# A change to a kernel

A Trainium2 kernel in Tile. Each change is traced through the code before it is run; then its result is given, and at the end why.

## The inputs

From the reference program:

~~~python
D_MODEL = 1024
BATCH = 1
SEQ = 512
DEPTH = 4
DEC_BATCH = 1
DEC_SEQ = 64
PAST_LEN = 256
CHUNK = 64
N_MIXERS = 3
N_A = (DEPTH + 2) // 3
N_B = (DEPTH + 1) // 3
N_C = DEPTH // 3
NORM_EPS = 1e-6
NEG_INF = -1e30
A_HEADS = 8
A_HEAD_DIM = D_MODEL // A_HEADS
A_WIDTH = A_HEADS * A_HEAD_DIM
A_BAND_CHUNKS = 9
A_REACH = (A_BAND_CHUNKS - 1) * CHUNK
A_REL_CLIP = 128
B_HEADS = 16
B_KV_HEADS = 4
B_HEAD_DIM = D_MODEL // B_HEADS
B_GROUP = B_HEADS // B_KV_HEADS
B_WIDTH = B_HEADS * B_HEAD_DIM
B_KV_WIDTH = B_KV_HEADS * B_HEAD_DIM
B_WINDOW = 128
B_BAND_CHUNKS = B_WINDOW // CHUNK + 1
B_REACH = B_WINDOW
C_HEADS = 16
C_NOPE = 64
C_ROPE = 32
C_QK = C_NOPE + C_ROPE
C_V = 64
C_Q_LORA = 512
C_KV_LORA = 256
C_WIDTH = C_HEADS * C_V
C_QBLOCK = 128
ROPE_THETA = 10000.0
kernel_name = 'hybrid_stream_encoder_step'
~~~

The reference program's inputs, by name, type and shape:

~~~text
x_prompt: float32 [1, 512, 1024]
x_sample: float32 [1, 64, 1024]
cache_a_k: float32 [2, 1, 256, 8, 128]
cache_a_v: float32 [2, 1, 256, 8, 128]
cache_b_k: float32 [1, 1, 128, 4, 64]
cache_b_v: float32 [1, 1, 128, 4, 64]
cache_c_kv: float32 [1, 1, 256, 256]
cache_c_kr: float32 [1, 1, 256, 32]
a_norm: float32 [2, 1024]
a_w_in: float32 [2, 1024, 4096]
a_q_norm: float32 [2, 128]
a_k_norm: float32 [2, 128]
a_rel_bias: float32 [2, 8, 257]
a_w_out: float32 [2, 1024, 1024]
b_norm: float32 [1, 1024]
b_w_in: float32 [1, 1024, 2560]
b_q_norm: float32 [1, 64]
b_k_norm: float32 [1, 64]
b_sinks: float32 [1, 16]
b_w_out: float32 [1, 1024, 1024]
c_norm: float32 [1, 1024]
c_w_in: float32 [1, 1024, 1824]
c_q_a_norm: float32 [1, 512]
c_w_qb: float32 [1, 512, 1536]
c_kv_a_norm: float32 [1, 256]
c_w_kvb: float32 [1, 256, 2048]
c_q_norm: float32 [1, 96]
c_k_norm: float32 [1, 96]
c_w_out: float32 [1, 1024, 1024]
~~~

## The kernel

This version passes the check below. Parts that the changes do not touch are left out, as marked.

~~~python
from contextlib import ExitStack
import numpy as np
import concourse.bass as bass
import concourse.tile as tile
from concourse import mybir
from concourse._compat import with_exitstack
F32 = mybir.dt.float32
F32R = mybir.dt.float32r
BF16 = mybir.dt.bfloat16
I32 = mybir.dt.int32
AF = mybir.ActivationFunctionType
ALU = mybir.AluOpType
AX = mybir.AxisListType.X
PSUM = bass.MemoryType.PSUM
D = 1024
KD = 8
SEQ = 512
DEC = 64
TOK = SEQ + DEC
PAST = 256
EPS = 1e-6
NEG = -1e30
WS = 4
QB = 4
QSB = 3
GP = {0: [2], 1: [3], 2: [4], 4: [5], 7: [6]}
POST = (6, 7)
CT = (7,)
WB = 8
BQ = 2
TT = [(0, 128), (128, 128), (256, 128), (384, 128), (512, 64)]
HALF = TOK // 2
WT = 2 * TOK + DEC
@with_exitstack
def encoder_step(ctx: ExitStack, tc: tile.TileContext, I, O):
    nc = tc.nc
    V, S, G, PE = nc.vector, nc.scalar, nc.gpsimd, nc.tensor
    ld = nc.sync.dma_start
    const = ctx.enter_context(tc.tile_pool(name="const", bufs=1))
    big = ctx.enter_context(tc.tile_pool(name="big", bufs=1))
    ogp = ctx.enter_context(tc.tile_pool(name="ogp", bufs=1))
    wp = ctx.enter_context(tc.tile_pool(name="wp", bufs=WB))
    work = ctx.enter_context(tc.tile_pool(name="work", bufs=2))
    tiny = ctx.enter_context(tc.tile_pool(name="tiny", bufs=6))
    ps = ctx.enter_context(tc.tile_pool(name="ps", bufs=2, space=PSUM))
    def sb(n, tag, bufs=None, dt=F32, pool=work):
        return pool.tile([128, n], dt, tag=tag, name=tag, bufs=bufs)
    def ps_mm():
        return ps.tile([128, 512], F32, tag="mm", name="mm", bufs=3)
    def ps_any(i):
        return ps_mm() if i % 5 < 3 else ps_s()
    def ps_s():
        return ps.tile([128, 512], F32, tag="s", name="s", bufs=2)
    def ps_t():
        return ps.tile([128, 512], F32, tag="t", name="t", bufs=2)
    def ps_o():
        return ps.tile([128, 512], F32, tag="o", name="o", bufs=1)
    def v3(ap, n):
        return ap.rearrange("p (a b) -> p a b", b=n)
    def v4(ap, m, n):
        return ap.rearrange("p (a b c) -> p a b c", b=m, c=n)
    def bc(ap, *shape):
        return ap.to_broadcast(list(shape))
    ident = sb(128, "ident", pool=const)
    flip = sb(128, "flip", pool=const)
    flip2 = sb(128, "flip2", pool=const)
    par = sb(32, "par", pool=const)
    der = sb(32, "der", pool=const)
    mhalf = sb(1, "mhalf", pool=const)
    V.memset(mhalf, -0.5)
    half = [sb(512, f"half{i}", pool=const) for i in range(2)]
    exz = sb(512, "exz", pool=const)
    for z in half:
        G.memset(z[DEC:], 0.0)
    G.memset(exz, 0.0)
    turn = [0]
    def rows_of(tn):
        if tn == 128:
            return sb(512, "qs", QSB)
        turn[0] ^= 1
        return half[turn[0]]
    ones = sb(128, "ones", pool=const)
    V.memset(ones, 1.0)
    rb = sb(TOK, "rb", pool=const)
    rr = sb(5, "rr", pool=const)
    ep = sb(5, "ep", pool=const)
    late = [None]
    weng = [V]
    def load_x(pool, src):
        xs = []
        for k in range(KD):
            xk = sb(TOK, f"x{k}", pool=pool)
            late[0] = ld(xk, src[128 * k : 128 * k + 128, :]).ins
            xs.append(xk)
        return xs
    def rstd(ss, tn, n, inv, t=None):
        r = sb(n, "nv", pool=tiny)[:tn]
        e = EPS if t is None else ep[:tn, t : t + 1]
        for lo, hi, f in inv if isinstance(inv, list) else [(0, n, inv)]:
            V.tensor_scalar(out=r[:, lo:hi], in0=ss[:, lo:hi], scalar1=f, scalar2=e, op0=ALU.mult, op1=ALU.add)
        G.tensor_tensor(out=r, in0=r, in1=bc(mhalf[:tn], tn, n), op=ALU.pow)
        return r
    def split(h, l, src, eng=None):
        S.activation(h, src, AF.Copy)
        (eng or G).tensor_tensor(out=l, in0=src, in1=h.bitcast(F32), op=ALU.subtract)
    def load_w(srcs, n, inner=None):
        w = sb(512, "ws", WS, pool=wp)
        c = 0
        for s in srcs:
            if inner:
                ld(v3(w[:, :n], inner), s)
            else:
                m = s.shape[-1]
                ld(w[:, c : c + m], s)
                c += m
        h = sb(512, "wh", dt=F32R, pool=wp)
        l = sb(512, "wl", dt=F32R, pool=wp)
        split(h[:, :n], l[:, :n], w[:, :n], weng[0])
        return h, l
    def load_chunk(w, cols, kn=KD):
        n = sum(c[1] for c in cols)
        return [load_w([w[128 * k : 128 * k + 128, c0 : c0 + cn] for c0, cn in cols], n) for k in range(kn)]
    def load_packed(w, c0, n):
        step = 512 // n
        pieces = []
        for k in range(0, KD, step):
            src = w[128 * k : 128 * (k + step), c0 : c0 + n].rearrange("(a p) c -> p a c", p=128)
            h, l = load_w([src], 512, n)
            pieces += [(h[:, n * i : n * i + n], l[:, n * i : n * i + n]) for i in range(step)]
        return pieces
    def lo_at(t0, nh):
        return nh if t0 == nh - DEC else nh + DEC + t0
    def mm_tok(xT, nh, t0, tn, pieces, n, p=None, c0=0, w0=0):
        p = p or ps_mm()
        last = len(pieces) - 1
        out = p[:, c0 : c0 + n]
        ws = slice(w0, w0 + n)
        for i, (h, l) in enumerate(pieces):
            if tn == 128:
                xh = xT[:, i, t0 : t0 + tn]
                xl = xT[:, i, nh + DEC + t0 : nh + DEC + t0 + tn]
                PE.matmul(out, xh, h[:, ws], start=(i == 0), stop=False)
                PE.matmul(out, xh, l[:, ws], start=False, stop=False)
                PE.matmul(out, xl, h[:, ws], start=False, stop=(i == last))
            else:
                xs = xT[:, i, nh - DEC : nh + DEC]
                PE.matmul(out, xs, h[:, ws], start=(i == 0), stop=False)
                PE.matmul(out, xs, l[:, ws], start=False, stop=(i == last))
        if tn == 128:
            return out
        lo = sb(512, "hl", 1)[:64, :n]
        S.activation(lo, out[64:128], AF.Copy)
        V.tensor_tensor(out=lo, in0=out[0:64], in1=lo, op=ALU.add)
        return lo
    def tr(out, in_, perm=None):
        PE.transpose(out, in_, perm or ident)
    def pairs_of(tn, n, w, op):
        qs = rows_of(tn) if tn == 128 else sb(512, "qs", QSB)
        pt = v3(ps_t()[:, : n * tn], tn)
        if tn == 128:
            op(v3(qs[:, : n * w], w), slice(0, n))
        else:
            for e in range(2):
                op(v3(qs[64 * e : 64 * e + 64, : n * w // 2], w), slice(e, n, 2))
        return qs, pt, 128 // tn
    def hl_evac(dst_h, dst_l, src):
        S.activation(dst_h, src, AF.Copy)
        V.tensor_tensor(out=dst_l, in0=src, in1=dst_h.bitcast(F32), op=ALU.subtract)
    def new_acc(pool):
        acc = sb(5 * 128, "acc", pool=pool)
        V.memset(acc[:, TOK:], 1.0)
        return acc
    def feed(k, xk, g, xT, pool, eng, acc):
        S.activation(xT[:, k, :TOK], xk, AF.Copy, scale=g[:, k : k + 1])
        V.scalar_tensor_tensor(out=xT[:, k, TOK + DEC :], in0=xk, scalar=g[:, k : k + 1], in1=xT[:, k, :TOK].bitcast(F32),
                               op0=ALU.mult, op1=ALU.subtract)
        S.activation(xT[:, k, TOK : TOK + DEC], xT[:, k, 2 * TOK :].bitcast(F32), AF.Copy)
        if k == 0:
            S.activation(acc[:, :TOK], xk, AF.Square, scale=1.0 / 32)
        else:
            sq = sb(TOK, "xsq", 2, pool=pool)
            S.activation(sq, xk, AF.Square, scale=1.0 / 32)
            eng.tensor_tensor(out=acc[:, :TOK], in0=acc[:, :TOK], in1=sq, op=ALU.add)
    def stats(pool, acc):
        pt = ps_t()
        for t in range(5):
            PE.matmul(pt[:, 2 * t : 2 * t + 2], acc[:, 128 * t : 128 * t + 128], ones[:, 0:2], start=True, stop=True)
        ve = sb(5, "ve", pool=tiny)
        V.tensor_scalar(out=ve, in0=v3(pt[:, :10], 2)[:, :, 0], scalar1=EPS, scalar2=None, op0=ALU.add)
        end = V.tensor_scalar(out=ep, in0=ve, scalar1=EPS, scalar2=None, op0=ALU.mult)
        G.tensor_tensor(out=rr, in0=ve, in1=bc(mhalf, 128, 5), op=ALU.pow)
        return end.ins
    def spread():
        for (a, b, ts) in ((0, SEQ, range(4)), (SEQ, TOK, (4,))):
            dg = sb(512, "ex", 4)
            for i, t in enumerate(ts):
                V.tensor_scalar(out=dg[:, 128 * i : 128 * i + 128], in0=ident, scalar1=rr[:, t : t + 1], scalar2=None, op0=ALU.mult)
            pb = ps_t()[:, : b - a]
            PE.matmul(pb, ones, dg[:, : b - a], start=True, stop=True)
            S.activation(rb[:, a:b], pb, AF.Copy)
    def og_tiles():
        pairs = [v3(sb(2 * TOK, f"o{b}", pool=ogp), TOK) for b in range(KD // 2)]
        return [p[:, m] for p in pairs for m in range(2)], pairs
    def big_xT():
        return v3(big.tile([128, KD * WT], F32R, tag="T", name="T"), WT)
    def gates(xT, w, c0, ogs, done=None):
        st = []
        def half(m, og, hf):
            if not st:
                st.append(load_packed(w, c0, 128 * len(ogs)))
            pieces = st[0]
            cs = slice(hf * HALF, hf * HALF + HALF)
            ls = slice(TOK + DEC + cs.start, TOK + DEC + cs.stop)
            p = ps_mm()[:, :HALF]
            for k, (h, l) in enumerate(pieces):
                wh = h[:, m * 128 : m * 128 + 128]
                wl = l[:, m * 128 : m * 128 + 128]
                PE.matmul(p, wh, xT[:, k, cs], start=(k == 0), stop=False)
                PE.matmul(p, wh, xT[:, k, ls], start=False, stop=False)
                PE.matmul(p, wl, xT[:, k, cs], start=False, stop=(k == KD - 1))
            zt = v3(sb(TOK, "sq", 2), HALF)
            z, th = zt[:, 0, :], zt[:, 1, :]
            V.tensor_tensor(out=z, in0=p, in1=rb[:, cs], op=ALU.mult)
            S.activation(th, z, AF.Tanh, scale=0.5)
            g = th if done else og[:, cs]
            V.scalar_tensor_tensor(out=g, in0=th, scalar=1.0, in1=z, op0=ALU.add, op1=ALU.mult)
            if done:
# ... lines 228 to 231 left out
    def run(units):
        for u in units:
            u()
    def mix(main, fill):
        n, f = len(main), 0
        for i, u in enumerate(main):
            u()
            while f < len(fill) * (i + 1) // n:
                fill[f]()
                f += 1
    def split_o(oT, b, src):
        S.activation(oT[:, b, :TOK], src, AF.Copy)
        (V if b % 2 == 0 else G).tensor_tensor(out=oT[:, b, TOK:], in0=src, in1=oT[:, b, :TOK].bitcast(F32), op=ALU.subtract)
# ... lines 245 to 261 left out
    def o_evac(dst, o_ps, has_gate=False):
        if has_gate:
            V.scalar_tensor_tensor(out=dst, in0=o_ps, scalar=0.5, in1=dst, op0=ALU.mult, op1=ALU.mult)
        else:
            S.activation(dst, o_ps, AF.Copy, scale=0.5)
    def layer_a(li, xT, first=None):
        w = I["a_w_in"][li]
        with tc.tile_pool(name=f"la{li}", bufs=1, reuse_waits="tile") as lp:
# ... lines 270 to 274 left out
                def unit(t, t0, tn):
                    if not st:
                        st.append(load_chunk(w, [(2048 + 512 * pp, 512)]))
                    if pp not in vs:
                        vs[pp] = v3(sb(5 * 512, "v", 2, pool=lp), 512)
                        G.memset(vs[pp][DEC:, 4, :], 0.0)
                    vt = vs[pp]
                    p = mm_tok(xT, TOK, t0, tn, st[0], 512, ps_any(t) if pieces else None)
                    S.activation(vt[:tn, t, :], p, AF.Copy, scale=rr[:tn, t : t + 1])
                    ld(O["av"][li, t0 : t0 + tn, 512 * pp : 512 * pp + 512], vt[:tn, t, :])
# ... lines 285 to 299 left out
                    def put(out, js):
                        V.tensor_tensor(out=out, in0=v3(p, 128)[:, js], in1=bc(r[:, js].unsqueeze(2), tn, out.shape[1], 128), op=ALU.mult)
# ... lines 302 to 319 left out
            def softmax_tail(e, tot, rows):
                ri = sb(1, "ri", pool=tiny)[:rows]
                V.reciprocal(ri, tot)
                V.tensor_scalar(out=e, in0=e, scalar1=ri, scalar2=None, op0=ALU.mult)
            R = I["a_rel"]
            def attn_units(pr):
# ... lines 326 to 328 left out
                def soft(s, bias, n, ex=None):
                    nm = sb(1, "nm", pool=tiny)
                    tot = sb(1, "tot", pool=tiny)
                    if ex is None:
                        ex = sb(512, "ex", 4)[:, :n]
                    V.tensor_tensor_reduce(out=ex, in0=s, in1=bias, scale=-1.0, scalar=1e38,
                                           op0=ALU.add, op1=ALU.min, accum_out=nm)
                    S.activation(ex, ex, AF.Exp, bias=nm, scale=-1.0, accum_out=tot)
                    softmax_tail(ex, tot, 128)
                    return ex
# ... lines 339 to 396 left out
                return heads + [sample]
            def gate(pr, done=lambda m: None):
                return gates(xT, w, 3072 + 256 * pr, ogs[2 * pr : 2 * pr + 2], done)
            run(v_units(0, first))
# ... lines 401 to 405 left out
            for p in range(4):
                fill = []
                if p < 3:
                    fill += qk_units(p + 1)
                if p == 1:
                    fill += v_units(1)
                if p > 0:
                    fill += gate(p - 1)
                mix(attn_units(p), fill)
        return ogs, lambda split: gate(3, lambda m: split(6 + m))
    def copy_caches(anchor):
        with tc.issue_after(anchor.ins):
            for la in range(2):
                ld(O["ak_c"][la], I["cache_a_k"][la, 0].rearrange("t h d -> t (h d)"))
                ld(O["av_c"][la], I["cache_a_v"][la, 0].rearrange("t h d -> t (h d)"))
            for nm in ("k", "v"):
                ld(O[f"b{nm}_c"], I[f"cache_b_{nm}"][0, 0, 64:].rearrange("t h d -> t (h d)"))
    def layer_b(xT):
        w = I["b_w_in"][0]
        with tc.tile_pool(name="lb", bufs=1, reuse_waits="tile") as lp:
            qg, kg = der[:, 2:3], par[:, 6:7]
            sk, sks, nsk, nsks = par[:, 8:24], par[:, 24:32], der[:, 8:24], der[:, 24:32]
            ogs, pairs = og_tiles()
            def rsb(n, tag, bufs=1):
                return sb(n, tag, bufs, dt=F32R, pool=lp)
            kh, kl = [v3(rsb(4 * SEQ, f"k{i}"), SEQ) for i in range(2)]
            kch, kcl = [v3(rsb(4 * 192, f"kc{i}"), 192) for i in range(2)]
            vt = v3(sb(5 * 256, "v", pool=lp), 256)
            G.memset(vt[DEC:, 4, :], 0.0)
            vc = sb(256, "vc", pool=lp)
            ld(vc, I["cache_b_v"][0, 0].rearrange("t h d -> t (h d)"))
            kst = v3(sb(512, "ex", 4), 128)
            with tc.issue_after(late[0]):
                for e in range(2):
                    ld(kst[64 * e : 64 * e + 64], I["cache_bkT"].rearrange("h p t -> p h t"))
            split(kch[:, :, :128], kcl[:, :, :128], kst)
            def hl(h, l, src, g):
                S.activation(h, src, AF.Copy, scale=g)
                V.scalar_tensor_tensor(out=l, in0=src, scalar=g, in1=h.bitcast(F32), op0=ALU.mult, op1=ALU.subtract)
            pieces = load_chunk(w, [(1024, 512)])
            for t, (t0, tn) in enumerate(TT):
                p = mm_tok(xT, TOK, t0, tn, pieces, 512)
                sq = sb(512, "sq", 2)[:tn, :256]
                S.activation(sq, p[:, :256], AF.Square)
                S.activation(vt[:tn, t, :], p[:, 256:], AF.Copy, scale=rr[:tn, t : t + 1])
                ss = sb(4, "nss", pool=tiny)[:tn]
                V.tensor_reduce(out=ss, in_=v3(sq, 64), axis=AX, op=ALU.add)
                r = rstd(ss, tn, 4, 1.0 / 64, t)
                qs = rows_of(tn)
                for d in range(2):
                    V.tensor_tensor(out=v4(qs[:tn], 2, 64)[:, :, d, :], in0=v3(p[:, :256], 64), in1=bc(r.unsqueeze(2), tn, 4, 64), op=ALU.mult)
                pt = v3(ps_t(), 128)
                for j in range(4):
                    tr(pt[:, j, :], qs[:, j * 128 : j * 128 + 128])
                if t < 4:
                    dh, dl = kh[:, :, t0 : t0 + tn], kl[:, :, t0 : t0 + tn]
                else:
                    dh, dl = kch[:, :, 128:], kcl[:, :, 128:]
                hl(dh, dl, pt[:, :, :tn], kg)
                if t > 2:
                    o0 = t0 - 384
                    ld(O["bv"][o0 : o0 + tn], vt[:tn, t, :])
                    st = v3(sb(512, "ex", 4), 128)[:64, :, :tn]
                    V.tensor_scalar(out=st, in0=pt[:64, :, :tn], scalar1=kg[:64], scalar2=None, op0=ALU.mult)
                    ld(O["bkT"].rearrange("h p t -> p h t")[:, :, o0 : o0 + tn], st)
            qTs = {}
            def q_units(g):
                w_ = []
                def unit(t, t0, tn):
                    if not w_:
                        w_.append(load_packed(w, g * 256, 256))
                        qTs[g] = v4(rsb(4 * SEQ, "q", BQ), 2, SEQ), v4(rsb(256, "qm", BQ), 2, DEC)
                    q, qm = qTs[g]
                    p = mm_tok(xT, TOK, t0, tn, w_[0], 256)
                    sq = sb(512, "sq", 2)[:tn, :256]
                    S.activation(sq, p, AF.Square)
                    ss = sb(4, "nss", pool=tiny)[:tn]
                    V.tensor_reduce(out=ss, in_=v3(sq, 64), axis=AX, op=ALU.add)
                    r = rstd(ss, tn, 4, 1.0 / 64, t)
                    def put(out, js):
                        i0, n = (js.start, 2) if js.step else (0, 4)
                        src, f = (p, r) if n == 4 else (p[:, 128 * i0 : 128 * i0 + 128], r[:, 2 * i0 : 2 * i0 + 2])
                        V.tensor_tensor(out=out.rearrange("p a (b c) -> p (a b) c", c=64), in0=v3(src, 64),
                                        in1=bc(f.unsqueeze(2), tn, n, 64), op=ALU.mult)
                    qs, pt, n = pairs_of(tn, 2, 128, put)
                    for i in range(2 // n):
                        tr(pt[:, i * n : i * n + n, :], qs[:, i * 128 : i * 128 + 128])
                    for e in range(2):
                        a, b = slice(64 * e, 64 * e + 64), slice(64 - 64 * e, 128 - 64 * e)
                        dst = q[:, e, :, t0 : t0 + tn] if t < 4 else qm[:, :, e, :]
                        S.activation(dst[a], pt[a, :, :tn], AF.Copy, scale=qg[a])
                        V.scalar_tensor_tensor(out=dst[b], in0=pt[a, :, :tn], scalar=qg[a], in1=dst[a].bitcast(F32),
                                               op0=ALU.mult, op1=ALU.subtract)
                return [lambda t=t, t0=t0, tn=tn: unit(t, t0, tn) for t, (t0, tn) in enumerate(TT)]
            def sink_tail(nm, sums, sinks, n):
                d = sb(n, "sd", pool=tiny)
                V.tensor_tensor(out=d, in0=nm, in1=sinks, op=ALU.add)
                e4 = sb(n, "se", pool=tiny)
                S.activation(e4, d, AF.Exp)
                V.tensor_tensor(out=d, in0=e4, in1=sums, op=ALU.add)
                ri = sb(n, "ri", pool=tiny)
                V.reciprocal(ri, d)
                return ri
            def attn_units(g):
                st = {}
                def head(t):
                    q = qTs[g][0]
                    if t == 0:
                        st["b"] = []
                        for e in range(2):
                            b_ = v3(sb(512, "bb", 3, pool=lp), 256)
                            ld(b_, I["bbias"][4 * g : 4 * g + 4].rearrange("(j e) p c -> e p j c", e=2)[e])
                            st["b"].append(b_)
                    biases = st["b"]
                    nk = 128 if t == 0 else 256
                    c0 = 0 if t == 0 else t - 1
                    nm = sb(4, "nm", pool=tiny)
                    sums = sb(4, "tot", pool=tiny)
                    exs = [v3(sb(512, "ex", 4), 256) for _ in range(2)]
                    ss = [v3(ps_s(), 256) for _ in range(2)]
                    for e in range(2):
                        for j in range(2):
                            qt = q[:, e, j, 128 * t : 128 * t + 128]
                            ks = slice(128 * c0, 128 * c0 + 256)
                            PE.matmul(ss[e][:, j, :], qt, kh[:, g, ks], start=True, stop=False)
                            PE.matmul(ss[e][:, j, :], qt, kl[:, g, ks], start=False, stop=True)
                    for e in range(2):
                        for j in range(2):
                            i = 2 * j + e
                            ex = exs[e][:, j, :nk]
                            V.tensor_tensor_reduce(out=ex, in0=ss[e][:, j, :nk], in1=biases[e][:, j, 256 - nk :], scale=-1.0,
                                                   scalar=nsk[:, 4 * g + i : 4 * g + i + 1], op0=ALU.add, op1=ALU.min,
                                                   accum_out=nm[:, i : i + 1])
                            S.activation(ex, ex, AF.Exp, bias=nm[:, i : i + 1], scale=-1.0, accum_out=sums[:, i : i + 1])
                    ri = sink_tail(nm, sums, sk[:, 4 * g : 4 * g + 4], 4)
                    for i in range(4):
                        e_ = exs[i % 2][:, i // 2, :nk]
                        V.tensor_scalar(out=e_, in0=e_, scalar1=ri[:, i : i + 1], scalar2=None, op0=ALU.mult)
                    ptl = []
                    for c in range(nk // 128):
                        pt = v4(ps_t(), 2, 128)
                        for e in range(2):
                            for j in range(2):
                                tr(pt[:, e, j, :], exs[e][:, j, 128 * c : 128 * c + 128])
                        pts = v4(sb(512, "pb", 5, pool=lp), 2, 128)
                        if c == 0:
                            S.activation(pts, pt, AF.Copy)
                        else:
                            V.tensor_copy(pts, pt)
                        ptl.append(pts)
                    st[t] = c0, ptl
                    if t % 2 == 1:
                        po = ps_o().rearrange("p (t j q) -> p t j q", t=2, j=2)
                        jobs = [(u, c, e) for u in (t, t - 1) for c in reversed(range(len(st[u][1]))) for e in range(2)]
                        def pv(u, c, e):
                            b0, tiles = st[u]
                            return PE.matmul(po[64 * e : 64 * e + 64, u % 2], vt[:, b0 + c, 64 * g : 64 * g + 64], tiles[c][:, e],
                                             start=(c == len(tiles) - 1), stop=(c == 0))
                        with tc.issue_after(pv(*jobs[0]).ins):
                            for job in jobs[1:]:
                                pv(*job)
                        for j in range(2):
                            o_evac(v3(ogs[2 * g + j][:, 128 * (t - 1) : 128 * (t + 1)], 128), po[:, :, j, :])
                def sample():
                    qm = qTs[g][1]
                    bs = v3(sb(384, "bs", 1, pool=lp), 192)
                    ld(bs, I["bbias_s"][2 * g : 2 * g + 2].rearrange("j p c -> p j c"))
                    s = v3(ps_s()[:, :384], 192)
                    nm = sb(2, "nm", pool=tiny)
                    sums = sb(2, "tot", pool=tiny)
                    exf = v3(exz, 256)
                    ex = exf[:, :, :192]
                    for j in range(2):
                        qt = qm[:, j].rearrange("p e q -> p (e q)")
                        PE.matmul(s[:, j, :], qt, kch[:, g, :], start=True, stop=False)
                        PE.matmul(s[:, j, :], qt, kcl[:, g, :], start=False, stop=True)
                    for j in range(2):
                        V.tensor_tensor_reduce(out=ex[:, j, :], in0=s[:, j, :], in1=bs[:, j, :], scale=-1.0,
                                               scalar=nsks[:, 2 * g + j : 2 * g + j + 1], op0=ALU.add, op1=ALU.min,
                                               accum_out=nm[:, j : j + 1])
                        S.activation(ex[:, j, :], ex[:, j, :], AF.Exp, bias=nm[:, j : j + 1], scale=-1.0, accum_out=sums[:, j : j + 1])
                    ri = sink_tail(nm, sums, sks[:, 2 * g : 2 * g + 2], 2)
                    for j in range(2):
                        V.tensor_scalar(out=ex[:, j, :], in0=ex[:, j, :], scalar1=ri[:, j : j + 1], scalar2=None, op0=ALU.mult)
                    pt = v4(ps_t(), 2, 128)
                    for j in range(2):
                        for c in range(2):
                            tr(pt[:, c, j, :], exf[:, j, 128 * c : 128 * c + 128])
                    pts = v4(sb(512, "pts", 2), 2, 128)
                    S.activation(pts, pt, AF.Copy)
                    po = v3(ps_o()[:, :128], 64)
                    for e in range(2):
                        r = slice(64 * e, 64 * e + 64)
                        PE.matmul(po[r], vc[:, 64 * g : 64 * g + 64], pts[:, 0, :, r], start=True, stop=False)
                    for e in range(2):
                        r = slice(64 * e, 64 * e + 64)
                        PE.matmul(po[r], vt[:, 4, 64 * g : 64 * g + 64], pts[:, 1, :, r], start=False, stop=True)
                    for j in range(2):
                        o_evac(ogs[2 * g + j][:, SEQ:], po[:, j, :])
                return [lambda t=t: head(t) for t in range(4)] + [sample]
            def gate(g, done=lambda m: None):
                return gates(xT, w, 1536 + 256 * g, ogs[2 * g : 2 * g + 2], done)
            G.memset(v3(exz, 256)[:, :, 192:], 0.0)
            run(q_units(0))
            spread()
            for g in range(4):
                fill = q_units(g + 1) if g < 3 else []
                if g > 0:
                    fill += gate(g - 1)
                mix(attn_units(g), fill)
            weng[0] = V
        return ogs, lambda split: gate(3, lambda m: split(6 + m))
        return ogs, lambda split: gate(3, lambda m: split(6 + m))
    def layer_c(xT):
        w = I["c_w_in"][0]
        with tc.tile_pool(name="lc", bufs=1, reuse_waits="tile") as lp:
            early = [sb(512, "ex", 4) for _ in range(3)]
            qag = early[2]
            ld(qag, I["c_q_a_norm"].to_broadcast([128, 512]))
            kvg = early[0][:, :256]
            ld(kvg, I["c_kv_a_norm"].to_broadcast([128, 256]))
            qgc = der[:, 3:4]
            cs = v3(sb(512, "sq", 2)[:, :160], 32)
            sn_ = v3(sb(512, "sq", 2)[:, :160], 32)
            for tab, nm in ((cs, "rope_cos"), (sn_, "rope_sin")):
                ld(tab[:, 0:4], I[nm][:SEQ].rearrange("(t p) c -> p t c", p=128))
                ld(tab[:64, 4], I[nm][SEQ:])
            tabs = {}
            for nm in ("c_q_norm", "c_k_norm"):
                gb = sb(32, f"gb{nm}", pool=lp)
                ld(gb, I[nm][:, 64:96].to_broadcast([128, 32]))
                if nm == "c_q_norm":
                    ta = v3(sb(5 * 32, "ta", pool=lp), 32)
                    tb = v3(sb(5 * 32, "tb", pool=lp), 32)
                else:
                    ta = v3(early[0][:, 256:416], 32)
                    tb = v3(early[1][:, :160], 32)
                for (sl, rows) in ((slice(0, 4), 128), (slice(4, 5), 64)):
                    n = sl.stop - sl.start
                    V.tensor_tensor(out=ta[:rows, sl], in0=cs[:rows, sl], in1=bc(gb[:rows].unsqueeze(1), rows, n, 32), op=ALU.mult)
                    for a, b in ((0, 16), (16, 0)):
                        V.tensor_tensor(out=tb[:rows, sl, a : a + 16], in0=sn_[:rows, sl, a : a + 16],
                                        in1=bc(gb[:rows, b : b + 16].unsqueeze(1), rows, n, 16), op=ALU.mult)
                tabs[nm] = (ta, tb)
            def rope(out, y, tab, t, tn, n, E=G):
                ta, tb = tab
                t1 = v3(sb(128, "r1", 1)[:tn, : 32 * n], 32)
                t2 = v3(sb(128, "r2", 1)[:tn, : 32 * n], 32)
                E.tensor_tensor(out=t1, in0=y, in1=bc(ta[:tn, t].unsqueeze(1), tn, n, 32), op=ALU.mult)
                for a, b in ((0, 16), (16, 0)):
                    E.tensor_tensor(out=t2[:, :, a : a + 16], in0=y[:, :, b : b + 16],
                                    in1=bc(tb[:tn, t, a : a + 16].unsqueeze(1), tn, n, 16), op=ALU.mult)
                E.tensor_tensor(out=out, in0=t1, in1=t2, op=ALU.add)
            lat = sb(8 * TOK + 4 * 832, "lat", dt=F32R, pool=lp)
            cq = v3(lat[:, : 4 * 2 * TOK], 2 * TOK)
            NK = 832
            ckv = v3(lat[:, 8 * TOK : 8 * TOK + 4 * NK], 2 * NK)
            kslot = [v3(sb(2 * NK, f"k{j}", pool=lp), NK) for j in range(2)]
            vslot = [v3(sb(7 * 128, f"v{j}", pool=lp), 128) for j in range(2)]
            for v_ in vslot:
                G.memset(v_[DEC:, 6, :], 0.0)
            krz = sb(32, "krz", pool=lp)
            G.memset(krz[DEC:], 0.0)
            G.memset(exz[:, 320:384], 0.0)
            pieces = load_chunk(w, [(0, 512)])
            for t, (t0, tn) in enumerate(TT):
                p = mm_tok(xT, TOK, t0, tn, pieces, 512)
                ss = sb(1, "nss", pool=tiny)[:tn]
                junk = sb(512, "sq", 2)[:tn]
                S.activation(junk, p, AF.Square, accum_out=ss)
                r = rstd(ss, tn, 1, 1.0 / 512, t)
                def put(out, js):
                    V.scalar_tensor_tensor(out=out, in0=v3(p, 128)[:, js], scalar=r, in1=v3(qag, 128)[:tn, js], op0=ALU.mult, op1=ALU.mult)
                c, pt, n = pairs_of(tn, 4, 128, put)
                for i in range(4 // n):
                    tr(pt[:, i * n : i * n + n, :], c[:, i * 128 : i * 128 + 128])
                l0 = lo_at(t0, TOK)
                hl_evac(cq[:, :, t0 : t0 + tn], cq[:, :, l0 : l0 + tn], pt[:, :, :tn])
            pieces = load_chunk(w, [(512, 288)])
            for t, (t0, tn) in enumerate(TT):
                p = mm_tok(xT, TOK, t0, tn, pieces, 288)
                ss = sb(2, "nss", pool=tiny)[:tn]
                junk = sb(512, "sq", 2)[:tn]
                S.activation(junk[:, :256], p[:, :256], AF.Square, accum_out=ss[:, 0:1])
                S.activation(junk[:, 256:288], p[:, 256:], AF.Square, accum_out=ss[:, 1:2])
                r = rstd(ss, tn, 2, [(0, 1, 1.0 / 256), (1, 2, 1.0 / 32)], t)
                cf = rows_of(tn)[:, :256]
                c = cf[:tn]
                V.scalar_tensor_tensor(out=c, in0=p[:, :256], scalar=r[:, 0:1], in1=kvg[:tn], op0=ALU.mult, op1=ALU.mult)
                y = sb(32, "y", 2)[:tn]
                V.tensor_scalar(out=y, in0=p[:, 256:], scalar1=r[:, 1:2], scalar2=None, op0=ALU.mult)
                kt = t if t < 4 else 6
                krf = sb(32, "kr", 2) if tn == 128 else krz
                kr = krf[:tn]
                rope(kr.unsqueeze(1), y.unsqueeze(1), tabs["c_k_norm"], t, tn, 1)
                ld(O["ckv"][t0 : t0 + tn], c)
                ld(O["ckr"][t0 : t0 + tn], kr)
                pt = v3(ps_t(), 128)
                for j in range(2):
                    tr(pt[:, j, :], cf[:, j * 128 : j * 128 + 128])
                tr(pt[:32, 2, :], krf)
                k0 = 128 * kt
                V.tensor_copy(kslot[0][64:96, 0, k0 : k0 + tn], pt[:32, 2, :tn])
                l0 = lo_at(k0, NK)
                S.activation(ckv[:, :, k0 : k0 + tn], pt[:, 0:2, :tn], AF.Copy)
                V.tensor_tensor(out=ckv[:, :, l0 : l0 + tn], in0=pt[:, 0:2, :tn],
                                in1=ckv[:, :, k0 : k0 + tn].bitcast(F32), op=ALU.subtract)
            cst = v3(sb(512, "sq", 2)[:, :512], 256)
            copy_caches(ld(cst, I["cache_ckvT"].rearrange("(k p) t -> p k t", p=128)))
            l0 = lo_at(SEQ, NK)
            split(ckv[:, :, 512:768], ckv[:, :, l0 : l0 + PAST], cst)
            ld(kslot[0][64:96, 0, 512:768], I["cache_ckrT"])
            for j, e in ((0, 1), (1, 0), (1, 1)):
                V.tensor_copy(kslot[j][64:96, e, :], kslot[0][64:96, 0, :])
            def q_units(g):
                st = {}
                def unit(t, t0, tn):
                    if not st:
                        st["w"] = load_chunk(I["c_w_qb"][0], [(384 * g, 384)], 4)
                        st["q"] = qs_[2 * g], qs_[2 * g + 1] = [v3(sb(2 * TOK, "q", QB, pool=lp), TOK) for _ in range(2)]
                    pieces, qT = st["w"], st["q"]
                    p = mm_tok(cq, TOK, t0, tn, pieces, 384)
                    rawf = rows_of(tn)[:, :384]
                    raw = rawf[:tn]
                    S.activation(raw, p, AF.Copy)
                    sq = sb(512, "sq", 2)[:tn, :384]
                    S.activation(sq, p, AF.Square)
                    ss = sb(8, "nss", pool=tiny)[:tn]
                    V.tensor_reduce(out=ss[:, 0:4], in_=v3(sq, 96)[:, :, :64], axis=AX, op=ALU.add)
                    V.tensor_reduce(out=ss[:, 4:8], in_=v3(sq, 96)[:, :, 64:], axis=AX, op=ALU.add)
                    r = rstd(ss, tn, 8, [(0, 4, 1.0 / 64), (4, 8, 1.0 / 32)])
                    qs = v3(raw, 96)
                    for (a, b, i) in ((0, 64, 0), (64, 96, 4)):
                        (V if a == 0 else G).tensor_tensor(out=qs[:, :, a:b], in0=qs[:, :, a:b], in1=bc(r[:, i : i + 4].unsqueeze(2), tn, 4, b - a), op=ALU.mult)
                    rope(qs[:, :, 64:], qs[:, :, 64:], tabs["c_q_norm"], t, tn, 4)
                    pt = v3(ps_t(), 128)
                    for j in range(4):
                        tr(pt[:96, j, :], v3(rawf, 96)[:, j, :])
                    for j in range(2):
                        S.activation(qT[j][:96, :, t0 : t0 + tn], pt[:96, 2 * j : 2 * j + 2, :tn], AF.Copy, scale=qgc[:96])
                return [lambda t=t, t0=t0, tn=tn: unit(t, t0, tn) for t, (t0, tn) in enumerate(TT)]
            kvw = {}
            def kv_units(pr):
                kT, vt = kslot[pr % 2], vslot[pr % 2]
                def unit(ts, tn):
                    if pr // 2 not in kvw:
                        kvw[pr // 2] = load_chunk(I["c_w_kvb"][0], [(256 * pr, 512)], 2)
                    pieces = kvw[pr // 2]
                    n = len(ts)
                    p = ps_mm()
                    for i, t in enumerate(ts):
                        r_ = mm_tok(ckv, NK, 128 * t, tn, pieces, 256, p, 256 * i, 256 * (pr % 2))
                    p = (p if n == 2 else r_)[:, : 256 * n]
                    p4 = v4(p, 2, 128)
                    rawf = rows_of(tn)[:, : 128 * n]
                    raw = rawf[:tn]
                    S.activation(v4(raw, 2, 64), p4[:, :, :, :64], AF.Copy)
                    sq = sb(512, "sq", 2)[:tn, : 128 * n]
                    S.activation(sq, raw, AF.Square)
                    S.activation(v4(vt[:tn, ts[0] : ts[0] + n, :].rearrange("p t c -> p (t c)"), 2, 64), p4[:, :, :, 64:], AF.Copy)
                    ss = sb(4, "nss", pool=tiny)[:tn, : 2 * n]
                    V.tensor_reduce(out=ss, in_=v3(sq, 64), axis=AX, op=ALU.add)
                    r = rstd(ss, tn, 2 * n, 1.0 / 64)
                    qs = raw
                    V.tensor_tensor(out=v3(qs, 64), in0=v3(qs, 64), in1=bc(r.unsqueeze(2), tn, 2 * n, 64), op=ALU.mult)
                    ptf = ps_t()
                    pt = ptf[:, : n * tn]
                    for i in range(n):
                        tr(ptf[:, 128 * i : 128 * i + 128], rawf[:, 128 * i : 128 * i + 128])
                    k0 = 128 * ts[0]
                    V.tensor_copy(kT[:64, 0, k0 : k0 + n * tn], pt[:64])
                    S.activation(kT[:64, 1, k0 : k0 + n * tn], pt[64:], AF.Copy)
                return [lambda ts=ts, tn=tn: unit(ts, tn) for ts, tn in (((0, 1), 128), ((2, 3), 128), ((4, 5), 128), ((6,), 64))]
            pall = [v3(sb(4 * SEQ, f"pa{e}", pool=lp), SEQ) for e in range(2)]
            cmask = sb(512, "cmask", pool=lp)
            G.memset(cmask, 0.0)
            G.memset(cmask[0:64, 448:512], NEG)
            def soft(s, n, mask):
                nm = sb(1, "nm", pool=tiny)
                ex = sb(512, "ex", 4)[:, :n] if mask else exz[:, :n]
                tot = sb(1, "tot", pool=tiny)
                if mask:
                    V.tensor_tensor_reduce(out=ex, in0=s, in1=cmask[:, 512 - n :], scale=-1.0, scalar=1e38,
                                           op0=ALU.add, op1=ALU.min, accum_out=nm)
                    S.activation(ex, ex, AF.Exp, bias=nm, scale=-1.0, accum_out=tot)
                else:
                    V.tensor_reduce(out=nm, in_=s, axis=AX, op=ALU.max, negate=True)
                    S.activation(ex, s, AF.Exp, bias=nm, accum_out=tot)
                ri = sb(1, "ri", pool=tiny)
                V.reciprocal(ri, tot)
                V.tensor_scalar(out=ex, in0=ex, scalar1=ri, scalar2=None, op0=ALU.mult)
                return ex
            def attn_units(blk):
                kT, vt = kslot[blk % 2], vslot[blk % 2]
                tmp, has = og[blk], blk not in POST
                def head(t, e):
                    qT = qs_[blk]
                    nk = 128 * (t + 1)
                    s = ps_s()[:, :nk]
                    PE.matmul(s, qT[:96, e, 128 * t : 128 * t + 128], kT[:96, e, :nk], start=True, stop=True)
                    ex = soft(s, nk, True)
                    pt = ps_t()[:, :nk]
                    for c in range(t + 1):
                        tr(pt[:, 128 * c : 128 * c + 128], ex[:, 128 * c : 128 * c + 128])
                    S.activation(pall[e][:, : t + 1, 128 * t : 128 * t + 128], v3(pt, 128), AF.Copy)
                    if e == 1 and t == 3:
                        po = ps_o()
                        for c in range(4):
                            for h in range(2):
                                PE.matmul(po[64 * h : 64 * h + 64, 128 * c :], vt[:, c, 64 * h : 64 * h + 64],
                                          pall[h][:, c, 128 * c :], start=(c == 0), stop=(c == 3))
                        o_evac(tmp[:, :SEQ], po, has)
                def sample():
                    qT = qs_[blk]
                    s = ps_s()[:, :320]
                    for e in range(2):
                        PE.matmul(s[64 * e : 64 * e + 64], qT[:96, e, SEQ:TOK], kT[:96, e, 512:832], start=True, stop=True)
                    soft(s, 320, False)
                    pt = v3(ps_t(), 128)
                    for c in range(3):
                        tr(pt[:, c, :], exz[:, 128 * c : 128 * c + 128])
                    pts = v3(sb(512, "pts", 2), 128)
                    S.activation(pts[:, 0:3, :], pt[:, 0:3, :], AF.Copy)
                    po = ps_o()[:, :64]
                    for c in range(3):
                        for e in range(2):
                            r = slice(64 * e, 64 * e + 64)
                            PE.matmul(po[r], vt[:, 4 + c, r], pts[:, c, r], start=(c == 0), stop=(c == 2))
                    o_evac(tmp[:, SEQ:], po, has)
                return [lambda t=t, e=e: head(t, e) for t in range(4) for e in range(2)] + [sample]
            og, _ = og_tiles()
            spread()
            qs_ = {}
            def gate(b, n=1, done=lambda m: None):
                return gates(xT, w, 800 + 128 * b, og[b : b + n], done if b in POST else None)
            mix(q_units(0) + kv_units(0), gate(0, 2))
            for p in range(8):
                fill = []
                if p < 7:
                    fill += kv_units(p + 1)
                if p < 6:
                    q = q_units(p // 2 + 1) if p % 2 == 0 else q
                    fill += q[:3] if p % 2 == 0 else q[3:]
                for b in GP.get(p, []):
                    fill += gate(b)
                mix(attn_units(p), fill)
        return og, lambda split: [u for b in CT for u in gate(b, done=lambda m: split(b))]
    layers = [("a", 0), ("b", 0), ("c", 0), ("a", 1)]
    gains = []
    for kind, li in layers:
        gains.append(sb(KD, f"g{kind}{li}", pool=const))
    def load_gain(i):
        kind, li = layers[i]
        ld(gains[i], I[f"{kind}_normT"][li])
# ... lines 860 to 862 left out
    with tc.tile_pool(name="xp0", bufs=1) as xp:
# ... lines 864 to 882 left out
    dp = ctx.enter_context(tc.tile_pool(name="dp", bufs=1, space=bass.MemoryType.DRAM))
    x_src = I["xT"]
    for i, (kind, li) in enumerate(layers):
# ... lines 886 to 891 left out
        x_new = dp.tile([D, TOK], F32, tag=f"xd{i}", name=f"xd{i}") if i < 3 else O["yT"]
        nxt = {}
        with tc.tile_pool(name=f"op{i}", bufs=1, reuse_waits="tile") as op:
# ... lines 895 to 897 left out
            def put(b):
                split_o(oT, b, ogs[b])
            def after(db, hf):
                rows = slice(128 * db, 128 * db + 128)
                if i == 3:
                    cs = slice(hf * HALF, hf * HALF + HALF)
                    ld(x_new[rows, cs], xs[db][:, cs])
                elif hf == 1:
                    if "xT" not in nxt:
                        nxt["xT"] = big_xT()
                    feed(db, xs[db], gains[i + 1], nxt["xT"], op, G, acc)
                    ld(x_new[rows], xs[db])
# ... lines 910 to 916 left out
        x_src = x_new
        xT = nxt.get("xT")
_OUTS = {
    "yT": (D, TOK),
# ... lines 921 to 954 left out
def kernel(**inputs):
# ... lines 956 to 972 left out
    wide = lambda v: np.tile(v, 128 // v.shape[0])
# ... lines 974 to 977 left out
    arrays["par"] = np.concatenate([np.stack(cols, 1), np.tile(sinks, (128, 1)),
# ... lines 979 to 981 left out
    ins = {k[3:]: nc.dram_tensor(k, v.shape, mybir.dt.from_np(v.dtype), kind="ExternalInput").ap() for k, v in arrays.items()}
    outs = {k: nc.dram_tensor(f"out_{k}", s, F32, kind="ExternalOutput").ap() for k, s in _OUTS.items()}
# ... lines 984 to 1011 left out
~~~

## The check

Each version is built for the chip and then run in the instruction-level simulator with its race detector on. The run must end, and the outputs must be finite and agree with the reference within bounds. A version can fail by a data race, a semaphore race, a deadlock, NaN or inf, wrong values, a read of memory that it has not written, or a refusal by the build. The simulator fills memory that was never written with NaN and refuses most reads of bytes that still belong to an earlier tile. Tile gives a tile its slot at its first write; tiles of one tag take their slots in the order in which the code first writes them, while other ready work may be reordered; a deadlock over slots is found when the kernel is built.

## Change 1, to the kernel above

~~~diff
--- before.py
+++ after.py
@@ -23,7 +23,7 @@
 WS = 4
 QB = 4
 QSB = 3
-GP = {0: [2], 1: [3], 2: [4], 4: [5], 7: [6]}
+GP = {0: [2], 1: [3], 4: [4], 6: [5], 7: [6]}
 POST = (6, 7)
 CT = (7,)
 WB = 8
@@ -610,8 +610,8 @@
             spread()
             for g in range(4):
                 fill = q_units(g + 1) if g < 3 else []
-                if g > 0:
-                    fill += gate(g - 1)
+                for b in {2: (0,), 3: (1, 2)}.get(g, ()):
+                    fill += gate(b)
                 mix(attn_units(g), fill)
             weng[0] = V
         return ogs, lambda split: gate(3, lambda m: split(6 + m))
~~~

### Trace

1. The diff, in order.
 - Hunk 1 alters `GP` from `{0: [2], 1: [3], 2: [4], 4: [5], 7: [6]}` to `{0: [2], 1: [3], 4: [4], 6: [5], 7: [6]}`. It moves `gate(4)` and `gate(5)` of `layer_c`, touching the `ogp` tag `o2` (`og[4]`, `og[5]`), tags `ws`/`wh`/`wl`, `sq` and PSUM tag `mm`.
 - Hunk 2 alters `layer_b`: gate 0 moves from g=1 to g=2, gate 1 from g=2 to g=3, and gate 2 stays at g=3. It touches `ogs[0:6]` and the same weight, `sq` and `mm` tags.

2. Hunk 2: does the gate follow its attention? `layer_b` calls `o_evac(dst, o_ps)` with `has_gate` False, so `S.activation(dst, o_ps, AF.Copy, scale=0.5)` only writes. Its `gate` passes `done=lambda m: None`, which is truthy, so `g = th if done else og[:, cs]` keeps the gate value in `th`. The product into `og` lies in the lines left out after `if done:`. By number: g=0 and g=1 run no gate; g=2 runs gate 0 on `ogs[0:2]`, written at g=0; g=3 runs gates 1 and 2 on `ogs[2:6]`, written at g=1 and g=2. Gate 3 remains in the returned lambda. Every gate 0 to 3 occurs once, after its block. This order closes.

3. Hunk 2: can the weight slots lock? `load_packed(w, c0, 256)` has step 2, so it makes 4 loads, 4 of the 8 `wh` and 4 of the 8 `wl` slots. At g=2, `q_units(3)` precedes gate 0: 4 + 4 = 8. At g=3 there are no q units; gate 1 takes 4 on its first half, finishes its uses, then gate 2 takes 4. Loading is lazy through `if not st:`, so no set needs a slot held by a later reader. `ws` has 4 slots and each is freed by its own `split`. No cycle is found in the printed lines.

4. Hunk 1: what must precede block 4? `tmp, has = og[blk], blk not in POST`, with `POST = (6, 7)`, gives `has` True for blocks 0 to 5. `o_evac` then runs `V.scalar_tensor_tensor(out=dst, in0=o_ps, scalar=0.5, in1=dst, ...)`, which reads `og[blk]` as the gate. For those blocks `gate` passes None, so the gate writes `og[:, cs]` directly, and must come earlier.
 - Block 0 and 1: `mix(q_units(0) + kv_units(0), gate(0, 2))`, before p=0.
 - Block 2: p=0. Block 3: p=1. Both precede their attention.
 - Block 4: now p=4, in the same `mix` as `attn_units(4)`.
 - Block 5: now p=6, after `attn_units(5)` at p=5.

5. Does interleaving at p=4 save block 4? The main list has 8 heads plus `sample`, 9 units. The fill holds `kv_units(5)` (4), `q[:3]` (3) and `gate(4)`. The end of `gates` is left out; taking `half(m, og, hf)` over two halves of `HALF` = 288 gives 2 units, so 9 in all. `mix` calls `u()` first, then fills while `f < i + 1`. The read `o_evac(tmp[:, :SEQ], po, has)` is in head t=3, e=1, main index 7. At that point fills 0 to 6 have been emitted, exactly the kv and q units. Gate halves come as fills 7 and 8, after indices 7 and 8. So the first access to `og[4]` is an operand read of 512 columns that no instruction of this layer has written. Even with another unit count, the last fill comes only after `sample`, so columns from 288 upward could not all be ready.

6. What do those bytes hold? `og[4]` and `og[5]` are halves of `v3(sb(2 * TOK, "o2", pool=ogp), TOK)`, bufs=1. Each layer calls `og_tiles()` anew, so the physical slot last held `layer_b`'s `o2` tile. With no gate write, the new tile's first write is this `o_evac`, which also reads it. Tile orders accesses already traced; it cannot move a later-traced gate ahead of this reader.

7. Does block 5 stand on its own? At p=5 `GP.get(5, [])` is empty. `o_evac` reads `og[5][:, :SEQ]`, the second half of `o2`, unwritten. Then `gate(5)` at p=6 overwrites the evacuated attention with the bare gate. Block 4's late halves likewise overwrite columns 0 to 575, a wrong-value consequence behind the illegal read.

8. Block 6 stays at p=7, after its p=6 attention, and `POST` makes it the multiply form; it is unaffected.

9. Weighing: hunk 2 shows no fault. Hunk 1 makes, on every schedule, block 4's evacuation read gate columns that still hold the previous layer's tile; block 5 repeats it. Wrong values would follow only if that read were let through. The forecast is a refused read of unwritten or stale tile bytes.

Verdict before the run: it reads memory that it has not written, or goes out of bounds (chance of passing: 2 in 100).

### Result

The version read memory that it had not written, or went out of bounds.

~~~text
RuntimeError: Attempt to read data for sbuf tensor o2_7629 (id: 1265) accessed memory that's potentially conflicting with
  - o2_3662 (line 47, id: 632)
~~~

## Trying a fix

Steps 5 and 6 found this fault: `o2_7629` (id 1265) is `layer_c`'s tile for `og[4]` and `og[5]`, read in `o_evac` while its bytes still belong to `o2_3662` (line 47, id 632), an earlier `o2` tile. Step 7's block 5 needs its gate moved too.

~~~diff
--- before.py
+++ after.py
@@ -24,5 +24,5 @@
 QB = 4
 QSB = 3
-GP = {0: [2], 1: [3], 4: [4], 6: [5], 7: [6]}
+GP = {0: [2], 1: [3], 3: [4], 4: [5], 7: [6]}
 POST = (6, 7)
 CT = (7,)
~~~

Gate 4 now ends in the mix at p=3 and gate 5 in the mix at p=4, each one block before the `o_evac` that reads it; gate 4 still runs later than before the change. At p=3 the `wh` sets are 4 for q, 2 for kv and 2 for the gate, 8 of 8, and q's last readers precede the gate. Hunk 2 stays as changed; its left-out lines in `gates` are the small remaining risk. Chance of passing: 93 in 100.

The patched version passed the check.

The run confirms that both gates, placed one block ahead, pass; the patched version was not run on a chip. The patch cures the fault, keeps the `layer_b` hunk, but gives up part of the change: gate 4 waits until p=3 instead of p=4, and gate 5 is back at its old p=4. The code shows another place, `POST`, whose blocks multiply after their attention. No run tested the `layer_b` hunk alone, nor block 5 alone.

## Why change 1 failed

The rule is the code's: for a block outside `POST`, the in-place `scalar_tensor_tensor` of `o_evac` needs its gate written earlier. Before the change `GP` kept to it, with gate 4 at p=2 and gate 5 at p=4, each in a `mix` that ended before its block's attention began. By the code a chip would be harmed too: it would multiply by old bytes, then the late gate would overwrite the product. Not run.

The trace in hindsight. The forecast was right. Steps 4 to 6 decided it, and the recount of 9 main units and 4 + 3 kv and q units before any gate agrees. The two gate halves in step 5 rest on the left-out end of `gates`, but the step's fallback covers another count, since the last fill always follows `sample`. The patched version passes with the moved `layer_b` gates kept, so the check found no fault with the order and slots of steps 2 and 3 in that version. It moves gate 5 as well as gate 4, so no run shows whether block 5's read alone would be refused, as step 9 expects when it says that block 5 repeats the fault.

To carry over. When gate units are moved in a schedule table, check for each block whether its evacuation reads the gate tile in place. If it does, the gate must be emitted before that block's `mix` reaches the evacuation; otherwise the block must be in the set that multiplies afterwards.
